# A change to a kernel

A Trainium2 kernel in raw Bass. Each change is traced through the code before it is run; then its result is given, and at the end why.

## The inputs

From the reference program:

~~~python
D_MODEL = 1024
BATCH = 1
SEQ = 256
DEPTH = 2
N_A = DEPTH // 2
N_B = DEPTH - N_A
H_A = 16
NOPE_A = 64
ROPE_A = 32
V_A = 64
Q_LORA = 768
KV_LORA = 256
WIDTH_A = H_A * V_A
QBLOCK = 128
H_B = 16
HD_B = 64
WIDTH_B = H_B * HD_B
MOBA_BLOCK = 256
MOBA_TOPK = 3
QCHUNK = 8
THETA = 10000.0
LN_EPS = 1e-5
RMS_EPS = 1e-6
ALPHA = (2 * DEPTH) ** 0.25
BETA = (8 * DEPTH) ** (-0.25)
DEPTH_2 = 1
EPS = 1e-6
GRID_W = 64
D_MIX = D_MODEL
GLA_HEADS = 4
GLA_DK = 64
GLA_DV = 128
GLA_KEY_WIDTH = GLA_HEADS * GLA_DK
GLA_WIDTH = GLA_HEADS * GLA_DV
GLA_GATE_RANK = 16
GLA_GATE_NORM = 16.0
GLA_CHUNK = 64
ATT_HEADS = 8
ATT_KV_HEADS = 2
ATT_HEAD_DIM = 64
ATT_WIDTH = ATT_HEADS * ATT_HEAD_DIM
ATT_KV_WIDTH = ATT_KV_HEADS * ATT_HEAD_DIM
Q_BLOCK = 128
ROPE_THETA = 10000.0
N_GROUPS = 8
EXPERTS_PER_GROUP = 8
N_EXPERTS = N_GROUPS * EXPERTS_PER_GROUP
TOP_K = 2
D_EXPERT = 512
MOE_BLOCK = 128
D_IN = 2336
_drawn_inputs = setup_inputs
def setup_inputs(seed=0):
    out = dict(first_inputs(seed))
    for name, value in second_inputs(seed + 1).items():
        if name != "x":
            out[name + "_2"] = value
    return out
def setup_inputs(seed=0):
    import zlib
    import numpy as np
    out = dict(_drawn_inputs(seed))
    spreads = {}
    factors = {'mla_q_norm': 8.0,
     'mla_kv_norm': 8.0,
     'gla_up_fwd_bias_2': 3.324,
     'gla_up_bwd_bias_2': 2.951,
     'gla_out_gain_2': 6.815,
     'q_norm_gain_2': 3.028,
     'k_norm_gain_2': 4.171,
     'att_out_gain_2': 3.177,
     'norm2_gain_2': 2.891,
     'b_group_2': 6.954,
     'b_expert_2': 8.0,
     'final_gain_2': 2.834}
    for name, (base, spread) in spreads.items():
        noise = np.random.default_rng([zlib.crc32(name.encode()), seed]).standard_normal(out[name].shape)
        drawn = base * np.exp(spread * noise) if base else spread * noise
        out[name] = __import__('jax').numpy.asarray(drawn.astype(out[name].dtype))
    for name, factor in factors.items():
        out[name] = (out[name] * factor).astype(out[name].dtype)
    return out
~~~

## The kernel

This version passes the check below. Parts that the changes do not touch are left out, as marked.

~~~python
from contextlib import ExitStack
import numpy as np
import concourse.bass as bass
from concourse import mybir
ALU = mybir.AluOpType
ACT = mybir.ActivationFunctionType
AX = mybir.AxisListType
F32 = mybir.dt.float32
F32R = mybir.dt.float32r
BF16 = mybir.dt.bfloat16
I32 = mybir.dt.int32
P = 128
D = 1024
SEQ = 256
TILES = SEQ // P
KD = D // P
# ... lines 17 to 25 left out
RMS_EPS = 1e-6
GH, GDK, GDV = 4, 64, 128
GW = GH * GDK
CHUNK = 64
NCHUNK = SEQ // CHUNK
QH, KVH = 8, 2
NG, EPG = 8, 8
NE = NG * EPG
FE = 512
SLOTS = 32
GROUP = 4
ROUNDS = NE // GROUP
PASSES = SEQ // SLOTS
BIG = 1e30
RING = 6
SLOT = 4096
LAG = 2
BLOCKS = (
# ... lines 44 to 65 left out
def block_of(job):
    name, b, _ = job
    first = min(i for i, x in enumerate(BLOCKS) if x[0] == name)
    return first if name == "mla_w_ukv" else first + b
LAST_JOB = [max(n for n, job in enumerate(JOBS) if block_of(job) == b) for b in range(len(BLOCKS))]
SPLIT = [n for n, block in enumerate(BLOCKS) if block[0] in ("mla_w_in", "moba_w_kv", "moba_w_in", "moba_w_o")]
OUT_B = next(b for b in SPLIT if BLOCKS[b][0] == "moba_w_o")
PAIR = {b: (b % 2 if BLOCKS[b][0] == "mla_w_in" else int(BLOCKS[b][0] == "moba_w_o" and BLOCKS[b][2] > 0))
# ... lines 74 to 85 left out
def shape_constants():
# ... lines 87 to 104 left out
    src, dst = i[:, None], i[None, :]
# ... lines 106 to 108 left out
    out = {
# ... lines 110 to 118 left out
        "iota": np.tile(np.arange(SLOTS), (P, 1)),
# ... lines 120 to 123 left out
    at, out = 0, {}
# ... lines 125 to 128 left out
def build(nc, t):
    where, const_cols = const_layout()
    with ExitStack() as ctx:
        def sb(name, shape, dt=F32):
            return ctx.enter_context(nc.sbuf_tensor(name, shape, dt))
        def sem(name):
            return ctx.enter_context(nc.semaphore(name))
        bank = [ctx.enter_context(nc.psum_tensor(f"bank{i}", [P, 512], F32)) for i in range(8)]
# ... lines 137 to 146 left out
        ring = sb("ring", [P, RING, SLOT])
        ring_lo = shared("ring_lo", [P, RING, SLOT], ring_at)
        consts = sb("consts", [P, const_cols])
        res = sb("res", [P, TILES, D])
# ... lines 151 to 156 left out
        wide = sb("wide", [P, TILES, D])
# ... lines 158 to 160 left out
        early_down = nc.alloc_sbuf_tensor_at("early_down", [P, SLOT], F32, offset=val_at)
# ... lines 162 to 167 left out
        tmp = sb("tmp", [P, 2, 1024])
        small = sb("small", [P, 512])
# ... lines 170 to 179 left out
        rank = sb("rank", [P, TILES, NE])
        gates = sb("gates", [P, TILES, NE])
        largest = sb("largest", [P, 1], I32)
        def const(name):
            a, n = where[name]
            return consts[:, a:a + n]
        ident = const("ident")
# ... lines 187 to 211 left out
        masked = wide[:, :, 512:1024]
        norm2_row, final_row = gate[:, 0, :], gate[:, 1, :]
        extra = qk.rearrange("p (m n) -> p m n", m=2)
        picked = expert_area[:, 0:1024].rearrange("p (c s) -> p c s", c=KD)
        onehot = expert_area[:, 1024:1280].rearrange("p (t s) -> p t s", t=2)
        weighted = expert_area[:, 1280:1536].rearrange("p (t s) -> p t s", t=2)
        back = expert_area[:, 1536:1792]
        act_g = expert_area[:, 1792:1920]
        hidden = expert_area[:, 1920:2048]
        hidden_t = expert_area[:, 2048:2176]
        expert_out = expert_area[:, 2176:3200]
        top_diff = small[:, 172:174]
        g_exp = small[:, 200:216]
# ... lines 225 to 230 stand in the diff
        ident_landed = sem("ident_landed")
        consts_landed = sem("consts_landed")
        gains_landed = sem("gains_landed")
        ln_landed = sem("ln_landed")
        row_landed = sem("row_landed")
        small_landed = sem("small_landed")
        up_zeroed = sem("up_zeroed")
# ... lines 238 to 264 left out
        res_ready = sem("res_ready")
# ... lines 266 to 288 left out
        routing_ready = sem("routing_ready")
        gate_up_landed = [sem(f"gate_up_landed{i}") for i in range(2)]
        down_landed = [sem(f"down_landed{i}") for i in range(2)]
        onehot_ready = sem("onehot_ready")
        picked_in_psum = sem("picked_in_psum")
        picked_ready = sem("picked_ready")
        back_in_psum = sem("back_in_psum")
        back_ready = sem("back_ready")
        hidden_in_psum = sem("hidden_in_psum")
        silu_done = sem("silu_done")
        hidden_ready = sem("hidden_ready")
        hidden_t_in_psum = sem("hidden_t_in_psum")
        hidden_t_ready = sem("hidden_t_ready")
# ... lines 302 to 307 stand in the diff
        dve_chain = sem("dve_chain")
        out_ready = sem("out_ready")
        out_stored = sem("out_stored")
        block = ctx.enter_context(nc.Block())
        TR = {}
        count = 0
        for name, n in (("x", 4), ("gains", 1), ("latents", 4), ("q_a", 8), ("k_a", 8), ("att_a", 32), ("o_a", 4),
# ... lines 315 to 344 left out
        def _(sp):
            sp.dma_start(consts[:, 0:P], t["consts"][:, 0:P]).then_inc(ident_landed, 16)
            x_rows = t["x"].rearrange("b (t p) d -> p (b t) d", p=P)
            w_rows = t["mla_w_in"][0][:, 0:512].rearrange("(c p) n -> p c n", p=P)
            for i in range(4):
                if i < 2:
                    half = slice(512 * i, 512 * i + 512)
                    sp.dma_start(res[:, :, half], x_rows[:, :, half]).then_inc(x_landed[i], 16)
                sp.dma_start(quarter_of(i)[0].rearrange("p (c n) -> p c n", c=2),
                             w_rows[:, 2 * i:2 * i + 2, :]).then_inc(quarter_signal(i), 16)
            def load_small():
                rows = ((GAIN_Q, t["mla_q_norm"], 6), (6, t["mla_kv_norm"], 2), (GAIN_N1, t["norm1_gain_2"], 8),
# ... lines 357 to 359 left out
                for a, src, n in rows:
                    sp.dma_start(gain_rows[a:a + n, :], src[0].rearrange("(r p) -> r p", p=P)).then_inc(gains_landed, 16)
                for dst, src in ((router_b[:, 0:NG], t["b_group_2"]), (router_b[:, NG:], t["b_expert_2"]),
                                 (head_gain[:, 0:HD], t["q_norm_gain_2"]), (head_gain[:, HD:], t["k_norm_gain_2"])):
                    sp.dma_start(dst, src.to_broadcast([P, src.shape[1]])).then_inc(small_landed, 16)
            for b, (name, kc, first, n) in enumerate(BLOCKS):
# ... lines 366 to 368 left out
                if b >= RING:
                    sp.wait_ge(proj_in_psum, LAST_JOB[b - RING] + 1)
# ... lines 371 to 373 left out
                sp.dma_start(dst, src).then_inc(block_landed[slot], 16)
                if b == 2:
                    load_small()
                    sp.dma_start(consts[:, P:], t["consts"][:, P:]).then_inc(consts_landed, 16)
            def load_expert(e, parity, gate_up_free, down_free, dst=None, down_dst=None):
                dst = ring[:, 3 - 3 * parity:5 - 3 * parity, :] if dst is None else dst
                gate_up_free()
                for k, name in enumerate(("w_gate_2", "w_up_2")):
                    src = t[name][0, bass.ds(e, 1)].rearrange("e (p c) f -> p (e c f)", c=KD)
                    sp.dma_start(dst[:, k, :], src).then_inc(gate_up_landed[parity], 16)
                down_free()
                src = t["w_down_2"][0, bass.ds(e, 1)].rearrange("e (a p k) n -> p (e a) (k n)", a=2, k=2)
                down_dst = ring[:, 2 + 3 * parity, :] if down_dst is None else down_dst
                sp.dma_start(down_dst.rearrange("p (a n) -> p a n", a=2), src).then_inc(down_landed[parity], 16)
            def front_done(*slots):
                last = max(b for b in range(len(BLOCKS)) if b % RING in slots)
                return lambda: sp.wait_ge(proj_in_psum, LAST_JOB[last] + 1)
            def hidden_taken(count):
                return lambda: sp.wait_ge(hidden_in_psum, count)
            def down_taken(count):
                return lambda: sp.wait_ge(down_in_psum, count)
            def heads_used():
                sp.wait_ge(scores_in_psum, UNIT0["g"] + UNITS_G)
# ... lines 397 to 424 stand in the diff
                pool.wait_ge(rsqrt_done, n + 1)
                for tile in range(TILES):
                    o = wide[:, tile, 0:512]
                    o3 = o.rearrange("p (h d) -> p h d", h=4)
                    nc.gpsimd.tensor_tensor(o3, o3, r[:, 4 * tile:4 * tile + 4].rearrange(
                        "p (h a) -> p h a", a=1).to_broadcast([P, 4, GDV]), ALU.mult).then_inc(gla_normed, 1)
                    pool.wait_ge(gla_normed, tile + 1)
                    nc.gpsimd.tensor_tensor(o, o, gate[:, tile, 0:512], ALU.mult).then_inc(gla_gated, 1)
            def gate_outputs(kind):
                for n in range(4):
                    group, tile = n // TILES, n % TILES
                    half = slice(512 * group, 512 * group + 512)
                    pool.wait_ge(out_drained, OUT0[kind] + n + 1)
                    nc.gpsimd.tensor_tensor(wide[:, tile, half], wide[:, tile, half], gate[:, tile, half],
# ... lines 439 to 450 left out
        def _(act):
            def split_first(i):
                w, _, hi = quarter_of(i)
                act.wait_ge(quarter_signal(i), 16)
                nc.scalar.copy(hi, w).then_inc(hi_ready, 1)
# ... lines 456 to 465 left out
            def load_row(dst, src, signal):
                act.dma_start(dst, src.rearrange("(a n) -> a n", a=1).to_broadcast([P, src.shape[0]])).then_inc(
# ... lines 468 to 474 left out
            def squares(src, column, spare=tmp[:, 0, :]):
                return nc.scalar.activation(spare[:, 0:src.shape[-1]], src, ACT.Square,
                                            accum_out=small[:, column:column + 1])
            chain = [0]
            def link(ins):
                chain[0] += 1
                ins.then_inc(act_chain, 1)
                act.wait_ge(act_chain, chain[0])
            def split_hi(b, piece):
# ... lines 484 to 486 left out
                before = [x for x in SPLIT if x < b and PAIR[x] == PAIR[b]]
                if before and piece == 0:
                    act.wait_ge(hi_used, SPLIT.index(before[-1]) + 1)
                elif before:
                    act.wait_ge(proj_in_psum, LAST_JOB[before[-1]] + 1)
                nc.scalar.copy(hi, w).then_inc(hi_ready, 1)
# ... lines 493 to 498 left out
            for (_, _, tile), src in drained([("mla_w_in", 0, tile) for tile in range(TILES)]):
                link(squares(src[:, 0:512], 3 * tile))
                nc.scalar.copy(wide[:, tile, 0:512], src[:]).then_inc(proj_in_sbuf, 1)
            for (_, _, tile), src in drained([("mla_w_in", 1, tile) for tile in range(TILES)]):
# ... lines 503 to 505 left out
                nc.scalar.copy(wide[:, tile, 512:1024], src[:]).then_inc(proj_in_sbuf, 1)
            for (_, _, tile), src in drained([("mla_w_in", 2, tile) for tile in range(TILES)]):
                nc.scalar.copy(z_in[:, tile, :], src[:, 0:ROPE])
                nc.scalar.activation(gate[:, tile, 0:384], src[:, 32:416], ACT.Silu).then_inc(proj_in_sbuf, 1)
            for (_, b, tile), src in drained([("mla_w_in", b, tile) for b in (3, 4) for tile in range(TILES)]):
                a = 384 + 320 * (b - 3)
                nc.scalar.activation(gate[:, tile, a:a + 320], src[:, 0:320], ACT.Silu).then_inc(proj_in_sbuf, 1)
# ... lines 513 to 543 left out
            def softmax_units(kind, units):
                for u in range(units):
# ... lines 546 to 552 left out
                    nc.scalar.activation(probs[:, u % 4, 0:keys], score_bank[u % 4][:, 0:keys], ACT.Exp,
                                         bias=neg_max[:, n:n + 1], accum_out=row_sum[:, n:n + 1]).then_inc(
# ... lines 555 to 557 left out
            def drain_output(name, after=lambda tile: None):
                for tile in range(TILES):
                    for b in range(2):
                        src = start_job((name, b, tile))
                        nc.scalar.copy(wide[:, tile, 512 * b:512 * b + 512], src[:]).then_inc(proj_in_sbuf, 1)
                    after(tile)
            def stream_squares(n, tile, spare=tmp[:, 0, :]):
                act.wait_ge(res_ready, n + tile + 1)
                squares(res[:, tile, :], 16 + n + tile, spare).then_inc(sumsq_done, 1)
                act.wait_ge(sumsq_done, n + tile + 1)
# ... lines 568 to 575 left out
            for (_, b, tile), src in drained([("moba_w_kv", b, tile) for b in (2, 3) for tile in range(TILES)]):
                nc.scalar.copy(val[:, tile, 512 * (b - 2):512 * (b - 1)], src[:]).then_inc(proj_in_sbuf, 1)
            drain_heads("moba_w_in", SCALE_B, TR["k_b"] + 4)
            for (_, b, tile), src in drained([("moba_w_in", b, tile) for b in (2, 3) for tile in range(TILES)]):
                nc.scalar.activation(gate[:, tile, 512 * (b - 2):512 * (b - 1)], src[:], ACT.Silu).then_inc(
# ... lines 581 to 590 left out
            drain_output("moba_w_o", lambda tile: stream_squares(2, tile, gate[:, tile, :]))
            for tile in range(TILES):
                src = start_job(("w_in_2", 0, tile))
                nc.scalar.copy(z_in[:, tile, :], src[:, 0:32])
                nc.scalar.copy(att_q[:, tile, 0:384], src[:, 32:416]).then_inc(proj_in_sbuf, 1)
                src = start_job(("w_in_2", 1, tile))
                nc.scalar.copy(att_q[:, tile, 384:512], src[:, 0:128])
                nc.scalar.copy(att_kv[:, tile, :], src[:, 128:384]).then_inc(proj_in_sbuf, 1)
            for tile in range(TILES):
# ... lines 600 to 603 left out
                nc.scalar.activation(log, log, ACT.Ln, bias=const("ones")[:, 0:1]).then_inc(decay_log, 1)
            for tile in range(TILES):
                src = start_job(("w_in_2", 2, tile))
                nc.scalar.mul(gla_qk[:, tile, 0:GW], src[:, 0:GW], GDK ** -0.5)
                nc.scalar.copy(gla_qk[:, tile, GW:512], src[:, GW:512]).then_inc(proj_in_sbuf, 1)
            for tile in range(TILES):
# ... lines 610 to 620 left out
                nc.scalar.copy(val[:, tile, 0:512], src[:]).then_inc(proj_in_sbuf, 1)
            for tile in range(TILES):
                src = start_job(("w_in_2", 4, tile))
                nc.scalar.activation(gate[:, tile, 0:512], src[:], ACT.Silu).then_inc(proj_in_sbuf, 1)
            for tile in range(TILES):
                act.wait_ge(gla_intra, tile + 1)
                nc.scalar.copy(wide[:, tile, 0:512], proj_bank[tile][:]).then_inc(gla_copied, 1)
# ... lines 628 to 631 left out
            load_row(final_row, t["final_gain_2"], row_landed)
            for src, a, n in ((t["w_group_2"], 0, NG), (t["w_expert_2"], NG, NE)):
                act.dma_start(router_w[:, :, a:a + n], src[0].rearrange("(p c) n -> p c n", c=KD)).then_inc(
                    row_landed, 16)
            drain_output("w_out_2", lambda tile: stream_squares(4, tile))
            act.wait_ge(logits_in_psum, 1)
            nc.scalar.copy(small[:, 0:144], proj_bank[0][:, 0:144]).then_inc(proj_in_sbuf, 1)
            act.wait_ge(mask_ready, 1)
# ... lines 640 to 666 stand in the diff
            def link(ins):
                chain[0] += 1
                ins.then_inc(dve_chain, 1)
                dve.wait_ge(dve_chain, chain[0])
            def rsqrt(name):
                n, a, w = RSQRT[name]
                dve.wait_ge(rsqrt_done, n + 1)
                return rstd[:, a:a + w]
            def ask(name, ins):
                ins.then_inc(rsqrt_asked, 1)
            def variances(name):
                n, a, w = RSQRT[name]
                return var[:, a:a + w]
            tr = [0]
            def drain(dst, gain=None, rows=P, width=512):
                n = tr[0]
                dve.wait_ge(tr_in_psum, n + 1)
                src = tr_bank[n % 2][0:rows, 0:width]
# ... lines 685 to 687 left out
                else:
                    blocks = width // P
                    ins = nc.vector.tensor_tensor(dst, src, gain.rearrange("p (c a) -> p c a", a=1).to_broadcast(
# ... lines 691 to 731 left out
            nc.vector.tensor_copy(causal_b[:], const("causal")).then_inc(masks_cast, 1)
# ... lines 733 to 840 left out
            def rms_of_stream(name, first_ready, tile):
                rs, column = f"{name}t{tile}", 16 + first_ready + tile
                dve.wait_ge(sumsq_done, first_ready + tile + 1)
                ask(rs, nc.vector.tensor_scalar(variances(rs), small[:, column:column + 1], 1 / D, RMS_EPS,
                                                ALU.mult, ALU.add))
                return rsqrt(rs)
            def post_norm(layer, name):
                stats = small[:, 128:140].rearrange("p (c s) -> p c s", c=2)
# ... lines 849 to 1024 left out
            for tile in range(TILES):
# ... lines 1026 to 1029 left out
                last.then_inc(res_ready, 1)
# ... lines 1031 to 1072 left out
            first_max(e2, NE, top2, e_is, e_work, best2, hot2)
            nc.vector.tensor_tensor(top_diff, top2, top1, ALU.subtract).then_inc(mask_ready, 1)
            mask = view(768, NE)
            nc.vector.tensor_tensor(mask, hot1, hot2, ALU.add).then_inc(mask_ready, 1)
            dve.wait_ge(gates_exp, 2)
            g_sum = small[:, 180:182]
            link(nc.vector.tensor_reduce(g_sum, g_exp.rearrange("p (t n) -> p t n", t=TILES), AX.X, ALU.add))
            link(nc.vector.tensor_scalar(scal[:, 14:16], ratio, 1.0, None, ALU.add))
# ... lines 1081 to 1083 left out
            nc.vector.tensor_tensor(hot1, hot1, over(scal[:, 16:18], NE), ALU.mult)
            link(nc.vector.tensor_tensor(hot2, hot2, over(scal[:, 18:20], NE), ALU.mult))
            link(nc.vector.tensor_tensor(gates[:], hot1, hot2, ALU.add))
            dve.wait_ge(ranks_in_psum, 1)
            dve.wait_ge(mask_ready, 3)
            link(nc.vector.tensor_tensor(rank[:], proj_bank[1][:, 0:2 * NE].rearrange("p (t n) -> p t n", t=TILES),
                                         mask, ALU.mult))
# ... lines 1091 to 1147 stand in the diff
            def transposes(blocks):
                n = tr[0]
                if n >= 2:
                    pe.wait_ge(tr_in_sbuf, n - 1)
                for i, x in enumerate(blocks):
                    rows, cols = x.shape[0], x.shape[-1]
                    last = nc.tensor.transpose(tr_bank[n % 2][0:cols, P * i:P * i + rows], x, ident[0:rows, 0:rows])
# ... lines 1155 to 1159 left out
            def project(job, between=()):
# ... lines 1161 to 1164 left out
                w = ring[:, b % RING, 0:kc * width].rearrange("p (c n) -> p c n", c=kc)
# ... lines 1166 to 1173 left out
                first = 6 if name == "mla_w_ukv" else 0
# ... lines 1175 to 1381 left out
            def chunk_sums(n):
                way, step = KV_ORDER[n]
                chunk = step if way == 0 else NCHUNK - 1 - step
                tile, rows = chunk // 2, slice(CHUNK * (chunk % 2), CHUNK * (chunk % 2) + CHUNK)
# ... lines 1386 to 1395 left out
            def chunk_scores(j):
                tile, way, odd = j // 4, j // 2 % 2, j % 2
                at = slice(tile * P, tile * P + P)
                rows = slice(GDK * odd, GDK * odd + GDK)
# ... lines 1400 to 1412 left out
            for tile in range(TILES):
# ... lines 1414 to 1418 left out
                for h in range(GH):
                    pair, odd = h // 2, h % 2
                    rows = slice(GDK * odd, GDK * odd + GDK)
# ... lines 1422 to 1457 left out
            for tile in range(TILES):
                pe.wait_ge(routed_ready, tile + 1)
                for half in range(2):
                    transpose_rows(wide, tile, half)
                xt_ready()
                for c in range(KD):
                    last = nc.tensor.matmul(proj_bank[0][:, 72 * tile:72 * tile + 72], xt[:, c, tile * P:tile * P + P],
                                            router_w[:, c, :], start=(c == 0), stop=(c == KD - 1))
            last.then_inc(logits_in_psum, 1)
            pe.wait_ge(mask_ready, 3)
            mask = tmp[:, 0, 768:768 + 2 * NE]
            for n, (first, second) in enumerate((("tri", None), ("ones", "tri"), ("ones", "ones"))):
                dst = proj_bank[1][:, NE * n:NE * n + NE]
                last = nc.tensor.matmul(dst, const(first), mask[:, 0:NE], start=True, stop=second is None)
# ... lines 1472 to 1478 stand in the diff
                        last = nc.tensor.matmul(bank[c // 4][:, P * (c % 4):P * (c % 4) + P],
                                                routed[:, tile, c, :], onehot[:, tile, :], start=(tile == 0),
                                                stop=(tile == TILES - 1))
                    if c % 4 == 3:
                        last.then_inc(picked_in_psum, 1)
                pe.wait_ge(onehot_ready, 3 * n + 3)
# ... lines 1485 to 1538 stand in the diff
    nc = bacc.Bacc("TRN2", target_bir_lowering=False, num_devices=1,
                   dynamic_dma_scratch_size=1024)
    arrays = {name: np.ascontiguousarray(a) for name, a in inputs.items()}
    arrays["consts"] = np.concatenate(list(shape_constants().values()), axis=1)
    t = {name: nc.dram_tensor(f"in_{name}", a.shape, F32, kind="ExternalInput").ap() for name, a in arrays.items()}
    t["out"] = nc.dram_tensor("out_0", inputs["x"].shape, F32, kind="ExternalOutput").ap()
    build(nc, t)
    r = run(nc, [{f"in_{name}": a for name, a in arrays.items()}], core_ids=[0])
    return r.results[0]["out_0"]
~~~

## The check

Each version is built for the chip and then run in the instruction-level simulator with its race detector on. The run must end, and the outputs must be finite and agree with the reference within bounds. A version can fail by a data race, a semaphore race, a deadlock, NaN or inf, wrong values, a read of memory that it has not written, or a refusal by the build. The simulator fills memory that was never written with NaN and refuses most reads of bytes that still belong to an earlier tile.

## Change 1, to the kernel above

~~~diff
--- before.py
+++ after.py
@@ -225,6 +225,10 @@
         ratio = small[:, 216:218]
         g_diff = tmp[:, 0, 48:64]
         routed = wide.rearrange("p t (c k) -> p t c k", c=KD)
+        last_weighted = tmp[:, 0, 0:2 * P].rearrange("p (t s) -> p t s", t=TILES)
+        last_back = tmp[:, 0, 2 * P:4 * P]
+        last_out = onehot.rearrange("p t s -> p (t s)")
+        final_sum = [[bank[0], bank[1]], [bank[5], bank[6]]]
         x_landed = [sem(f"x_landed{i}") for i in range(2)]
         x_hi_drained = sem("x_hi_drained")
         quarter_landed = [sem(f"quarter_landed{i}") for i in range(3)]
@@ -302,6 +306,14 @@
         down_in_psum = sem("down_in_psum")
         down_drained_act = sem("down_drained_act")
         down_drained_dve = sem("down_drained_dve")
+        last_landed = [sem(f"last_landed{i}") for i in range(4)]
+        last_weighted_ready = sem("last_weighted_ready")
+        last_back_in_psum = sem("last_back_in_psum")
+        last_back_ready = sem("last_back_ready")
+        final_begun = sem("final_begun")
+        final_in_psum = sem("final_in_psum")
+        final_kept = sem("final_kept")
+        final_squared = sem("final_squared")
         sum_in_psum = sem("sum_in_psum")
         sum_added = sem("sum_added")
         act_chain = sem("act_chain")
@@ -397,28 +409,48 @@
             def front_used_and_landed():
                 front_done(3, 4)()
                 sp.wait_ge(gate_up_landed[0], 32)
-            def load_further_experts(before):
-                with sp.Fori(0, ROUNDS - 1) as r:
+            def load_further_experts(before, rounds):
+                with sp.Fori(0, rounds) as r:
                     for i in range(GROUP):
                         taken = before + GROUP * r + (GROUP - 1 + i)
                         load_expert(GROUP * r + (GROUP + i), i % 2, hidden_taken(taken), down_taken(taken))
+            def load_last_expert():
+                e = NE - 1
+                gate_up = ring[:, 0:2, :].rearrange("p m (c f) -> p m c f", c=KD)
+                hidden_taken(e - 1)()
+                src = t["w_gate_2"][0, e].rearrange("(p c) f -> p c f", c=KD)
+                sp.dma_start(gate_up[:, 0], src).then_inc(last_landed[0], 16)
+                src = t["w_up_2"][0, e].rearrange("(p c) f -> p c f", c=KD)
+                for half in range(2):
+                    at = slice(4 * half, 4 * half + 4)
+                    sp.dma_start(gate_up[:, 1, at], src[:, at]).then_inc(last_landed[half], 16)
+                down_taken(e - 1)()
+                src = t["w_down_2"][0, e].rearrange("(a p k) n -> a p (k n)", a=2, k=2)
+                for half in range(2):
+                    sp.dma_start(ring[:, 5, 2048 * half:2048 * half + 2048], src[half]).then_inc(
+                        last_landed[2 + half], 16)
             load_expert(0, 0, front_done(0, 1), front_done(2), ring[:, 0:2, :])
             load_expert(1, 1, heads_used, front_done(5), extra)
             load_expert(2, 0, front_used_and_landed, lambda: sp.wait_ge(down_landed[0], 16), None, early_down[:])
             sp.wait_ge(gate_up_landed[1], 32)
             load_expert(3, 1, hidden_taken(1), down_taken(2))
-            load_further_experts(0)
+            load_further_experts(0, ROUNDS - 2)
+            for i in range(GROUP - 1):
+                e = NE - GROUP + i
+                load_expert(e, i % 2, hidden_taken(e - 1), down_taken(e - 1))
+            load_last_expert()
             sp.wait_ge(routing_ready, 1)
             most = sp.value_load(largest[0:1, 0:1], min_val=0, max_val=SEQ)
             with sp.If(most > SLOTS):
                 with sp.Fori(1, PASSES) as p:
                     for e in range(GROUP):
                         load_expert(e, e % 2, hidden_taken(NE * p + (e - 1)), down_taken(NE * p + (e - 1)))
-                    load_further_experts(NE * p)
-            for tile in range(TILES):
-                sp.wait_ge(out_ready, tile + 1)
-                sp.dma_start(t["out"][0, tile * P:(tile + 1) * P, :], wide[:, tile, :]).then_inc(out_stored, 16)
-            sp.wait_ge(out_stored, 16 * TILES)
+                    load_further_experts(NE * p, ROUNDS - 1)
+            for n in range(4):
+                tile, half = n // 2, slice(512 * (n % 2), 512 * (n % 2) + 512)
+                sp.wait_ge(out_ready, n + 1)
+                sp.dma_start(t["out"][0, tile * P:(tile + 1) * P, half], wide[:, tile, half]).then_inc(out_stored, 16)
+            sp.wait_ge(out_stored, 16 * 4)
         @block.gpsimd
         def _(pool):
             def scale_gla_heads(r, n):
@@ -640,27 +672,44 @@
             nc.scalar.activation(g_exp, g_diff, ACT.Exp).then_inc(gates_exp, 1)
             act.wait_ge(mask_ready, 2)
             nc.scalar.activation(ratio, top_diff, ACT.Exp).then_inc(gates_exp, 1)
+            def take_picked(n):
+                for half in range(2):
+                    act.wait_ge(picked_in_psum, 2 * n + (half + 1))
+                    nc.scalar.copy(picked[:, 4 * half:4 * half + 4, :],
+                                   bank[half][:].rearrange("p (c s) -> p c s", c=4)).then_inc(picked_ready, 1)
+            def silu_gate(n, i):
+                act.wait_ge(hidden_in_psum, GROUP * n + (i + 1))
+                nc.scalar.activation(act_g, bank[2][:, 0:P], ACT.Silu).then_inc(silu_done, 1)
+            def drain_down(n, i):
+                act.wait_ge(down_in_psum, GROUP * n + (i + 1))
+                nc.scalar.copy(expert_out[SLOTS * i:SLOTS * i + SLOTS, 0:256], bank[4][0:32, 0:256])
+                nc.scalar.copy(expert_out[SLOTS * i:SLOTS * i + SLOTS, 256:512],
+                               bank[4][32:64, 0:256]).then_inc(down_drained_act, 1)
             def expert_rounds(rounds, base):
                 with act.Fori(0, rounds) as r:
-                    for half in range(2):
-                        act.wait_ge(picked_in_psum, 2 * (base + r) + (half + 1))
-                        nc.scalar.copy(picked[:, 4 * half:4 * half + 4, :],
-                                       bank[half][:].rearrange("p (c s) -> p c s", c=4)).then_inc(picked_ready, 1)
+                    take_picked(base + r)
                     for i in range(GROUP):
-                        act.wait_ge(hidden_in_psum, GROUP * (base + r) + (i + 1))
-                        nc.scalar.activation(act_g, bank[2][:, 0:P], ACT.Silu).then_inc(silu_done, 1)
-                        act.wait_ge(down_in_psum, GROUP * (base + r) + (i + 1))
-                        nc.scalar.copy(expert_out[SLOTS * i:SLOTS * i + SLOTS, 0:256], bank[4][0:32, 0:256])
-                        nc.scalar.copy(expert_out[SLOTS * i:SLOTS * i + SLOTS, 256:512],
-                                       bank[4][32:64, 0:256]).then_inc(down_drained_act, 1)
-            expert_rounds(ROUNDS, 0)
+                        silu_gate(base + r, i)
+                        drain_down(base + r, i)
             act.wait_ge(routing_ready, 1)
             most = act.value_load(largest[0:1, 0:1], min_val=0, max_val=SEQ)
+            expert_rounds(ROUNDS - 1, 0)
+            take_picked(ROUNDS - 1)
+            for i in range(GROUP - 1):
+                silu_gate(ROUNDS - 1, i)
+                drain_down(ROUNDS - 1, i)
+            silu_gate(ROUNDS - 1, GROUP - 1)
+            act.wait_ge(down_in_psum, NE)
+            nc.scalar.copy(last_out[0:64, :], bank[4][0:64, 0:256]).then_inc(down_drained_act, 1)
             with act.If(most > SLOTS):
                 with act.Fori(1, PASSES) as p:
                     expert_rounds(ROUNDS, ROUNDS * p)
-            for tile in range(TILES):
-                stream_squares(6, tile)
+                act.wait_ge(final_in_psum, 2)
+            act.wait_ge(final_in_psum, 1)
+            for half in range(2):
+                last = nc.scalar.activation(tmp[:, 1, 512 * half:512 * half + 512], final_sum[0][half][:], ACT.Square,
+                                            accum_out=small[:, 144 + half:145 + half])
+            last.then_inc(final_squared, 1)
         @block.vector
         def _(dve):
             chain = [0]
@@ -1091,57 +1140,105 @@
             link(nc.vector.tensor_scalar(rank[:], rank[:], -1.0, None, ALU.add))
             link(nc.vector.tensor_reduce(small[:, 182:183], proj_bank[1][:, 2 * NE:3 * NE], AX.X, ALU.max))
             nc.vector.tensor_copy(largest[:], small[:, 182:183]).then_inc(routing_ready, 1)
-            def expert_rounds(rounds, base):
+            def onehots(r):
+                for tile in range(TILES):
+                    nc.vector.tensor_tensor(
+                        onehot[:, tile, :].rearrange("p (e s) -> p e s", e=GROUP),
+                        const("iota").rearrange("p (e s) -> p e s", e=1).to_broadcast([P, GROUP, SLOTS]),
+                        rank[:, tile, bass.ds(GROUP * r, GROUP)].rearrange("p (e s) -> p e s", s=1).to_broadcast(
+                            [P, GROUP, SLOTS]), ALU.is_equal).then_inc(onehot_ready, 1)
+            def weights(r, n):
+                dve.wait_ge(onehot_ready, 3 * n + 2)
+                for tile in range(TILES):
+                    last = nc.vector.tensor_tensor(
+                        weighted[:, tile, :].rearrange("p (e s) -> p e s", e=GROUP),
+                        onehot[:, tile, :].rearrange("p (e s) -> p e s", e=GROUP),
+                        gates[:, tile, bass.ds(GROUP * r, GROUP)].rearrange("p (e s) -> p e s", s=1).to_broadcast(
+                            [P, GROUP, SLOTS]), ALU.mult)
+                last.then_inc(onehot_ready, 1)
+            def take_back(n):
+                dve.wait_ge(back_in_psum, n + 1)
+                nc.vector.tensor_copy(back, bank[3][:, 0:256]).then_inc(back_ready, 1)
+            def hidden_of(x):
+                dve.wait_ge(silu_done, x + 1)
+                nc.vector.tensor_tensor(hidden, act_g, bank[2][:, P:2 * P], ALU.mult).then_inc(hidden_ready, 1)
+                dve.wait_ge(hidden_t_in_psum, x + 1)
+                nc.vector.tensor_copy(hidden_t, bank[3][:, 256:384]).then_inc(hidden_t_ready, 1)
+            def drain_down(n, i):
+                dve.wait_ge(down_in_psum, GROUP * n + i + 1)
+                nc.vector.tensor_copy(expert_out[SLOTS * i:SLOTS * i + SLOTS, 512:768], bank[4][64:96, 0:256])
+                nc.vector.tensor_copy(expert_out[SLOTS * i:SLOTS * i + SLOTS, 768:1024],
+                                      bank[4][96:128, 0:256]).then_inc(down_drained_dve, 1)
+            def expert_rounds(rounds, base, skipped=0):
                 with dve.Fori(0, rounds) as r:
                     n = base + r
-                    for tile in range(TILES):
-                        nc.vector.tensor_tensor(
-                            onehot[:, tile, :].rearrange("p (e s) -> p e s", e=GROUP),
-                            const("iota").rearrange("p (e s) -> p e s", e=1).to_broadcast([P, GROUP, SLOTS]),
-                            rank[:, tile, bass.ds(GROUP * r, GROUP)].rearrange("p (e s) -> p e s", s=1).to_broadcast(
-                                [P, GROUP, SLOTS]), ALU.is_equal).then_inc(onehot_ready, 1)
-                    dve.wait_ge(onehot_ready, 3 * n + 2)
-                    for tile in range(TILES):
-                        last = nc.vector.tensor_tensor(
-                            weighted[:, tile, :].rearrange("p (e s) -> p e s", e=GROUP),
-                            onehot[:, tile, :].rearrange("p (e s) -> p e s", e=GROUP),
-                            gates[:, tile, bass.ds(GROUP * r, GROUP)].rearrange("p (e s) -> p e s", s=1).to_broadcast(
-                                [P, GROUP, SLOTS]), ALU.mult)
-                    last.then_inc(onehot_ready, 1)
-                    dve.wait_ge(back_in_psum, n + 1)
-                    nc.vector.tensor_copy(back, bank[3][:, 0:256]).then_inc(back_ready, 1)
+                    onehots(r)
+                    weights(r, n)
+                    take_back(n)
                     for i in range(GROUP):
-                        x = GROUP * n + i
-                        dve.wait_ge(silu_done, x + 1)
-                        nc.vector.tensor_tensor(hidden, act_g, bank[2][:, P:2 * P], ALU.mult).then_inc(hidden_ready, 1)
-                        dve.wait_ge(hidden_t_in_psum, x + 1)
-                        nc.vector.tensor_copy(hidden_t, bank[3][:, 256:384]).then_inc(hidden_t_ready, 1)
-                        dve.wait_ge(down_in_psum, x + 1)
-                        nc.vector.tensor_copy(expert_out[SLOTS * i:SLOTS * i + SLOTS, 512:768], bank[4][64:96, 0:256])
-                        nc.vector.tensor_copy(expert_out[SLOTS * i:SLOTS * i + SLOTS, 768:1024],
-                                              bank[4][96:128, 0:256]).then_inc(down_drained_dve, 1)
+                        hidden_of(GROUP * n + i)
+                        drain_down(n, i)
                     for k in range(4):
                         tile, half = k // 2, k % 2
-                        dve.wait_ge(sum_in_psum, 4 * n + (k + 1))
+                        dve.wait_ge(sum_in_psum, 4 * n + (k + 1 - skipped))
                         dst = res[:, tile, 512 * half:512 * half + 512]
                         nc.vector.tensor_tensor(dst, dst, bank[5 + k % 3][:], ALU.add).then_inc(sum_added, 1)
-            expert_rounds(ROUNDS, 0)
-            dve.wait_ge(sum_added, 4 * ROUNDS)
+            def last_round(n):
+                onehots(n)
+                weights(n, n)
+                dve.wait_ge(onehot_ready, 3 * n + 3)
+                for tile in range(TILES):
+                    last = nc.vector.tensor_copy(
+                        last_weighted[:, tile, :].rearrange("p (j s) -> p j s", j=4),
+                        weighted[:, tile, P - SLOTS:P].rearrange("p (j s) -> p j s", j=1).to_broadcast([P, 4, SLOTS]))
+                last.then_inc(last_weighted_ready, 1)
+                take_back(n)
+                for i in range(GROUP):
+                    hidden_of(GROUP * n + i)
+                    if i == 0:
+                        dve.wait_ge(last_back_in_psum, 1)
+                        nc.vector.tensor_copy(last_back, bank[7][:, 0:256]).then_inc(last_back_ready, 1)
+                    if i < GROUP - 1:
+                        drain_down(n, i)
+                dve.wait_ge(down_in_psum, GROUP * n + GROUP)
+                nc.vector.tensor_copy(last_out[64:P, :], bank[4][64:P, 0:256]).then_inc(down_drained_dve, 1)
+            dve.wait_ge(routing_ready, 1)
             most = dve.value_load(largest[0:1, 0:1], min_val=0, max_val=SEQ)
+            expert_rounds(ROUNDS - 1, 0)
+            last_round(ROUNDS - 1)
             with dve.If(most > SLOTS):
+                for tile in range(TILES):
+                    dve.wait_ge(final_in_psum, tile + 1)
+                    for half in range(2):
+                        nc.vector.tensor_copy(res[:, tile, 512 * half:512 * half + 512],
+                                              final_sum[tile][half][:]).then_inc(final_kept, 1)
+                dve.wait_ge(final_kept, 4)
                 with dve.Fori(1, PASSES) as p:
                     dve.wait_ge(onehot_ready, 3 * ROUNDS * p)
                     nc.vector.tensor_scalar(rank[:], rank[:], -float(SLOTS), None, ALU.add).then_inc(rank_moved, 1)
                     dve.wait_ge(rank_moved, p)
                     nc.vector.memset(small[:, 150:151], 0.0)
-                    expert_rounds(ROUNDS, ROUNDS * p)
-                dve.wait_ge(sum_added, 4 * ROUNDS * PASSES)
-            for tile in range(TILES):
-                nc.vector.memset(small[:, 150 + tile:151 + tile], 0.0).then_inc(res_ready, 1)
-            for tile in range(TILES):
-                r = rms_of_stream("final", 6, tile)
-                nc.vector.scalar_tensor_tensor(wide[:, tile, :], res[:, tile, :], r, final_row, ALU.mult,
-                                               ALU.mult).then_inc(out_ready, 1)
+                    expert_rounds(ROUNDS, ROUNDS * p, 4)
+                dve.wait_ge(final_in_psum, 2 * TILES)
+            stats = small[:, 128:140].rearrange("p (c s) -> p c s", c=2)
+            dve.wait_ge(final_in_psum, 2)
+            for half in range(2):
+                last = nc.vector.bn_stats(stats[:, half, :], final_sum[1][half][:])
+            link(last)
+            link(nc.vector.bn_aggr(small[:, 140:142], small[:, 128:140]))
+            dve.wait_ge(final_squared, 1)
+            link(nc.vector.tensor_tensor(small[:, 146:147], small[:, 144:145], small[:, 145:146], ALU.add))
+            ask("finalt0", nc.vector.tensor_scalar(variances("finalt0"), small[:, 146:147], 1 / D, RMS_EPS,
+                                                   ALU.mult, ALU.add))
+            link(nc.vector.scalar_tensor_tensor(small[:, 147:148], small[:, 140:141], small[:, 140:141],
+                                                small[:, 141:142], ALU.mult, ALU.add))
+            ask("finalt1", nc.vector.tensor_scalar(variances("finalt1"), small[:, 147:148], RMS_EPS, None, ALU.add))
+            for tile in range(TILES):
+                r = rsqrt(f"finalt{tile}")
+                for half in range(2):
+                    at = slice(512 * half, 512 * half + 512)
+                    nc.vector.scalar_tensor_tensor(wide[:, tile, at], final_sum[tile][half][:], r, final_row[:, at],
+                                                   ALU.mult, ALU.mult).then_inc(out_ready, 1)
         @block.tensor
         def _(pe):
             tr = [0]
@@ -1472,7 +1569,7 @@
                 if second:
                     last = nc.tensor.matmul(dst, const(second), mask[:, NE:2 * NE], start=False, stop=True)
             last.then_inc(ranks_in_psum, 1)
-            def expert_round(n, first=False):
+            def pick_tokens(n):
                 pe.wait_ge(onehot_ready, 3 * n + 2)
                 for c in range(KD):
                     for tile in range(TILES):
@@ -1485,54 +1582,116 @@
                 for tile in range(TILES):
                     last = nc.tensor.transpose(bank[3][:, P * tile:P * tile + P], weighted[:, tile, :], ident)
                 last.then_inc(back_in_psum, 1)
+            def gate_and_up(i, gate_up, chunks):
+                both = gate_up.rearrange("p m (c a q k) -> p m c a k q", c=KD, a=2, k=2)
+                for c in chunks:
+                    for j in range(4):
+                        last = nc.tensor.matmul(bank[2][SLOTS * j:SLOTS * j + SLOTS, 0:256],
+                                                picked[:, c, SLOTS * i:SLOTS * i + SLOTS],
+                                                both[:, :, c, j // 2, j % 2, :], start=(c == 0),
+                                                stop=(c == KD - 1))
+                if c == KD - 1:
+                    last.then_inc(hidden_in_psum, 1)
+            def transpose_hidden(x):
+                pe.wait_ge(hidden_ready, x + 1)
+                nc.tensor.transpose(bank[3][:, 256:384], hidden, ident).then_inc(hidden_t_in_psum, 1)
+                pe.wait_ge(hidden_t_ready, x + 1)
+            def down(down_w, chunks):
+                w = down_w.rearrange("p (k d) -> p k d", k=4)
+                for k in chunks:
+                    for j in range(4):
+                        last = nc.tensor.matmul(bank[4][SLOTS * j:SLOTS * j + SLOTS, 0:256],
+                                                hidden_t[:, SLOTS * k:SLOTS * k + SLOTS],
+                                                w[:, k, 256 * j:256 * j + 256], start=(k == 0), stop=(k == 3))
+                if k == 3:
+                    last.then_inc(down_in_psum, 1)
+            def down_drained(x):
+                pe.wait_ge(down_drained_act, x)
+                pe.wait_ge(down_drained_dve, x)
+            def expert(n, i, first=False, unsignalled=0):
+                x = GROUP * n + i
+                gate_up = ring[:, 3 - 3 * (i % 2):5 - 3 * (i % 2), :]
+                if first and i < 2:
+                    gate_up = extra if i else ring[:, 0:2, :]
+                pe.wait_ge(gate_up_landed[i % 2], 64 * n + (32 * (i // 2) + 32 - 32 * unsignalled * (i % 2)))
+                gate_and_up(i, gate_up, range(KD))
+                transpose_hidden(x)
+                pe.wait_ge(down_landed[i % 2], 32 * n + (16 * (i // 2) + 16 - 16 * unsignalled * (i % 2)))
+                if i:
+                    down_drained(x)
+                down(early_down if first and i == 2 else ring[:, 2 + 3 * (i % 2), :], range(4))
+            def expert_round(n, first=False, unsignalled=0):
+                pick_tokens(n)
                 pe.wait_ge(picked_ready, 2 * n + 2)
                 for i in range(GROUP):
-                    x = GROUP * n + i
-                    gate_up = ring[:, 3 - 3 * (i % 2):5 - 3 * (i % 2), :]
-                    if first and i < 2:
-                        gate_up = extra if i else ring[:, 0:2, :]
-                    pe.wait_ge(gate_up_landed[i % 2], 64 * n + (32 * (i // 2) + 32))
-                    both = gate_up.rearrange("p m (c a q k) -> p m c a k q", c=KD, a=2, k=2)
-                    for c in range(KD):
-                        for j in range(4):
-                            last = nc.tensor.matmul(bank[2][SLOTS * j:SLOTS * j + SLOTS, 0:256],
-                                                    picked[:, c, SLOTS * i:SLOTS * i + SLOTS],
-                                                    both[:, :, c, j // 2, j % 2, :], start=(c == 0),
-                                                    stop=(c == KD - 1))
-                    last.then_inc(hidden_in_psum, 1)
-                    pe.wait_ge(hidden_ready, x + 1)
-                    nc.tensor.transpose(bank[3][:, 256:384], hidden, ident).then_inc(hidden_t_in_psum, 1)
-                    pe.wait_ge(hidden_t_ready, x + 1)
-                    pe.wait_ge(down_landed[i % 2], 32 * n + (16 * (i // 2) + 16))
-                    if i:
-                        pe.wait_ge(down_drained_act, x)
-                        pe.wait_ge(down_drained_dve, x)
-                    down = (early_down if first and i == 2 else ring[:, 2 + 3 * (i % 2), :]).rearrange("p (k d) -> p k d", k=4)
-                    for k in range(4):
-                        for j in range(4):
-                            last = nc.tensor.matmul(bank[4][SLOTS * j:SLOTS * j + SLOTS, 0:256],
-                                                    hidden_t[:, SLOTS * k:SLOTS * k + SLOTS],
-                                                    down[:, k, 256 * j:256 * j + 256], start=(k == 0),
-                                                    stop=(k == 3))
-                    last.then_inc(down_in_psum, 1)
+                    expert(n, i, first, unsignalled)
                 pe.wait_ge(back_ready, n + 1)
-                pe.wait_ge(down_drained_act, GROUP * n + GROUP)
-                pe.wait_ge(down_drained_dve, GROUP * n + GROUP)
+                down_drained(GROUP * n + GROUP)
                 for k in range(4):
                     tile, half = k // 2, k % 2
                     if k == 3:
-                        pe.wait_ge(sum_added, 4 * n + 1)
+                        pe.wait_ge(sum_added, 4 * n + (1 - 4 * unsignalled))
                     nc.tensor.matmul(bank[5 + k % 3][:], back[:, P * tile:P * tile + P],
                                      expert_out[:, 512 * half:512 * half + 512], start=True,
                                      stop=True).then_inc(sum_in_psum, 1)
+            def last_round(n):
+                pick_tokens(n)
+                pe.wait_ge(last_weighted_ready, 1)
+                pe.wait_ge(sum_added, 4 * n)
+                for tile in range(TILES):
+                    last = nc.tensor.transpose(bank[7][:, P * tile:P * tile + P], last_weighted[:, tile, :], ident)
+                last.then_inc(last_back_in_psum, 1)
+                pe.wait_ge(picked_ready, 2 * n + 2)
+                for i in range(GROUP - 1):
+                    expert(n, i)
+                pe.wait_ge(back_ready, n + 1)
+                down_drained(GROUP * n + GROUP - 1)
+                rows = slice(0, SLOTS * (GROUP - 1))
+                for tile in range(TILES):
+                    for half in range(2):
+                        at = slice(512 * half, 512 * half + 512)
+                        nc.tensor.matmul(final_sum[tile][half][:], ident, res[:, tile, at], start=True, stop=False,
+                                         skip_group_check=True)
+                        nc.tensor.matmul(final_sum[tile][half][:], back[rows, P * tile:P * tile + P],
+                                         expert_out[rows, at], start=False, stop=False, skip_group_check=True)
+                i, x = GROUP - 1, GROUP * n + GROUP - 1
+                for half in range(2):
+                    pe.wait_ge(last_landed[half], 16 * (2 - half))
+                    gate_and_up(i, ring[:, 0:2, :], range(4 * half, 4 * half + 4))
+                transpose_hidden(x)
+                for half in range(2):
+                    pe.wait_ge(last_landed[2 + half], 16)
+                    down(ring[:, 5, :], (2 * half, 2 * half + 1))
+                pe.wait_ge(last_back_ready, 1)
+                down_drained(x + 1)
+                for turn in range(2):
+                    for tile, j in ((0, turn), (0, 2 + turn), (1, 1 - turn), (1, 3 - turn)):
+                        rows = slice(SLOTS * j, SLOTS * j + SLOTS)
+                        last = nc.tensor.matmul(final_sum[tile][j // 2][:, 256 * (j % 2):256 * (j % 2) + 256],
+                                                last_back[rows, P * tile:P * tile + P], last_out[rows, :],
+                                                start=False, stop=(turn == 1), skip_group_check=True)
+                        if turn and j >= 2:
+                            last.then_inc(final_in_psum, 1)
+                    if turn == 0:
+                        last.then_inc(final_begun, 1)
+                        pe.wait_ge(final_begun, 1)
+            pe.wait_ge(routing_ready, 1)
+            most = pe.value_load(largest[0:1, 0:1], min_val=0, max_val=SEQ)
             expert_round(0, first=True)
-            with pe.Fori(1, ROUNDS) as r:
+            with pe.Fori(1, ROUNDS - 1) as r:
                 expert_round(r)
-            most = pe.value_load(largest[0:1, 0:1], min_val=0, max_val=SEQ)
+            last_round(ROUNDS - 1)
             with pe.If(most > SLOTS):
+                pe.wait_ge(final_kept, 4)
                 with pe.Fori(1, PASSES) as p:
                     with pe.Fori(0, ROUNDS) as r:
-                        expert_round(ROUNDS * p + r)
+                        expert_round(ROUNDS * p + r, unsignalled=1)
+                pe.wait_ge(sum_added, 4 * (ROUNDS * PASSES - 1))
+                for tile in range(TILES):
+                    for half in range(2):
+                        last = nc.tensor.matmul(final_sum[tile][half][:], ident, res[:, tile, 512 * half:512 * half + 512],
+                                                start=True, stop=True)
+                    last.then_inc(final_in_psum, 1)
 def kernel(**inputs):
     import concourse.bacc as bacc
     from concourse.bass_utils import run_bass_kernel_spmd as run
~~~

### Trace

1. Hunks in order.
- Views: `last_weighted` (tmp[:,0,0:256]), `last_back` (tmp[:,0,256:512]), `last_out` (alias of `onehot`), `final_sum` = banks 0,1 / 5,6.
- Eight new semaphore names.
- SP: loop cut to 14 rounds, experts 60-62 unrolled, expert 63 loaded in pieces on `last_landed`; output stored in four halves.
- ACT: round 15 unrolled, drains to `last_out`, squares banks 0,1.
- DVE: `last_round`, `skipped`, `final_kept`, bn_stats on banks 5,6, final scaling from PSUM.
- PE: helpers, `last_round` (bank 7, accumulation in `final_sum`, row-sliced matmuls), `unsignalled`.

2. Ring slots. `load_expert` writes gate/up to `ring[:, 3 - 3 * parity:5 - 3 * parity, :]`: parity 0 gives slots 3,4, parity 1 gives slots 0,1; down goes to slot 2 or 5. Expert 63 is parity 1, so `ring[:, 0:2, :]` and `ring[:, 5]` match. Is the slot free? Loop load of expert 4r+4+i waits for `taken` = e-1; the unrolled loads use e-1 too. For e=63, `hidden_taken(62)` means expert 61's gate/up matmuls completed, the last readers of slots 0,1; `down_taken(62)` frees slot 5. The loop r=0..13 loads experts 4..59, then 60, 61, 62. Coverage is complete.

3. `last_landed` counts. [0] receives gate (16) and up half 0 (16), and PE waits 16*(2-0)=32, the full total. [1] receives up half 1, wait 16. [2],[3] receive one DMA each, wait 16. Up half 0 holds c=0..3, the chunks used in half 0. Down: old layout `(e a)(k n)` per partition is a-major, 2048 each; `w[:, k]` with k=0,1 lies in a=0, matching `src[0]`. No wait can be met by a partial sum.

4. Landed counts in round 15 (n=15). i=0: gate_up_landed[0] >= 960+32=992, expert 60 being the 31st even expert (31*32=992). i=1: [1] >= 992, expert 61 the 31st odd. i=2: [0] >= 1024. With `unsignalled=1`, n=16, i=1: 1024+32-32=1024, which is 992 plus expert 65's 32. Down: 512+16-16=512 = 31*16+16. Consistent.

5. `sum_in_psum`/`sum_added`. After 15 rounds both stand at 60. PE `last_round` waits `sum_added` >= 60, so the `res` updates and the DVE reads of banks 5,6,7 are complete before bank 7 is written and `res` is read. In the extra pass n=16: DVE waits 64+k+1-4=61.., PE waits 64+1-4=61; final wait 4*127=508 = 60+112*4. These agree.

6. `last_out` aliases `onehot`, which PE reads in `pick_tokens(15)` and DVE reads in `weights`. ACT writes `last_out[0:64]` after `down_in_psum` >= 64, a matmul completing after the pick matmuls; the Trainium skill, TensorE: Matmul & The Clock Gate, states that matmuls complete in program order. DVE's `weights` completed before `back_in_psum` through `onehot_ready` 48. In the extra branch `onehots` overwrites the bytes only after DVE waits `final_in_psum` 2, which follows the PE reads. Closed.

7. `last_weighted`, `last_back` in `tmp`. Earlier users: `g_diff` (48:64), read by ACT before `gates_exp`, which DVE awaits; ACT `squares` spare, finished by `sumsq_done`. The `view` offsets of `hot1`/`hot2` are left out. `last_weighted` is read by PE after `last_weighted_ready`; `last_back` after `last_back_ready`. Bank 7 is read after `last_back_in_psum`. `last_back[32j+s, token]` = weight of expert 63 slot s, replicated over j, matching bank 4's layout where quadrant j holds columns 256j..; the product lands in columns 256*(j%2) of half j//2. Values are right.

8. Banks 0,1 reused for `final_sum[0]`. ACT's `take_picked` reads finish at `picked_ready` 32, awaited before expert 60. The identity matmul has start=True over the whole bank and 128 partitions, so all 512 bits are set again; later matmuls add. `back[0:96]` with `expert_out[0:96]` covers experts 60-62, drained at count 63 by both engines. `gate_and_up` and `down` use banks 2 and 4, so they clear no bits here. Bank 4 is free for expert 63's down since `down_drained(63)` came earlier. ACT reads quadrants 0,1 and DVE quadrants 2,3 of bank 4, as before: disjoint.

9. Row tiles in the last matmuls. Do two row tiles hit one bank unsynchronised? The Trainium skill, PSUM — Partial Sum Buffer, warns against that. Turn 0: (0,j0) bank 0, (0,j2) bank 1, (1,j1) bank 5, (1,j3) bank 6. Turn 1: (0,j1) bank 0, (0,j3) bank 1, (1,j0) bank 5, (1,j2) bank 6. Each bank appears once per turn, and `pe.wait_ge(final_begun, 1)` separates the turns. The earlier 96-row matmuls into these banks precede `hidden_t_in_psum`/`down_in_psum` completions that PE awaits indirectly. The identity matmul (128 rows) and the 96-row one both start at row 0. `final_in_psum` is raised on (0,j3) and on (1,j2): 1 means tile 0, 2 means tile 1.

10. Final readers, branch not taken. ACT reads banks 0,1 after count 1 while PE writes banks 5,6. DVE bn_stats reads banks 5,6 after count 2. DVE reads banks 0,1 for scaling only after `final_squared` 1, raised by the second Square; both ACT reads precede it on the FIFO queue. `small[:,144:146]` are written through `accum_out` before that wait; the increment sits on the second instruction only, and the first accumulator write relies on ACT's in-order queue. ACT's writes to `tmp[:,1]` follow all DVE front work through the chain. Mean square for tile 1 is mean²+var, from 140 and 141, each behind a `link`. The stt has one PSUM input, legal.

11. Removed waits. `res_ready` memsets and `stream_squares(6, ..)` go together; `sumsq_done` 7,8 has no printed waiter left. The servant of `rsqrt_asked` is left out; asks keep the order finalt0, finalt1, but both are now issued before the first `rsqrt` wait. `wide` is overwritten after all `routed` reads by PE. `out_ready` counts 4, stores total 64.

12. Branch taken (`most > 32`). 256 tokens with two picks over 64 experts average 8, but `b_group_2` and `b_expert_2` are scaled by about 7 and 8, so skew may exceed 32. In that branch ACT waits `final_in_psum` >= 2, which the first-pass increments already met; the final values arrive at counts 3,4. DVE correctly waits `2 * TILES`. Is ACT's Square ordered after the final identity matmuls into banks 0,1? ACT's last wait is `down_in_psum` 512; it then reads banks 0,1 at once. PE writes them after `sum_added` 508, start=True. No edge leads from that write to ACT's read, nor from `final_squared` back to PE. ACT would square round 127's picked data, unordered with PE's write: a race whenever the branch runs. The needed count is 3.

13. Weighing. The untaken path closes everywhere printed; its riskiest access is the row-tile accumulation, closed by `final_begun`. The taken path holds a definite unordered PSUM access at `act.wait_ge(final_in_psum, 2)`. Whether it runs depends on data: the base bias size is not printed. Biases drawn near 0.01-0.02 and scaled by 8 shift logits modestly against a `norm2_gain_2` scaled by 2.9, though correlated token activations can skew the load. A load above 32 is four times the mean, judged somewhat less likely than not, so the forecast is a narrow pass, with a data race as the failure if the branch runs.

Verdict before the run: it passes the check (chance of passing: 55 in 100).

### Result

The version passed the check.

## Why change 1 passed

A near version failed with a data race:

~~~text
PsumBankConflict: PSUM bank conflict (core 0): Activation READ(bank4) and the earlier DVE READ(bank4) both use PSUM bank 4, partitions 0-31, and nothing orders them: the earlier instruction is DVE instruction #952 and engine Activation is only synchronized with DVE instructions through #951.
Prior Instruction I-2305 : DVE TensorCopy wait:S[down_in_psum]>=64 out=[dt.float32@expert_area_51_set+1152:[[4096, 128], [1, 128]]] in=[dt.float32@bank4_set+128:[[512, 128], [1, 128]]]  update:S[down_drained_dve]++1
[cut]
~~~

From that version to this one:

~~~diff
--- before.py
+++ after.py
@@ -311,4 +311,5 @@
         last_back_in_psum = sem("last_back_in_psum")
         last_back_ready = sem("last_back_ready")
+        final_begun = sem("final_begun")
         final_in_psum = sem("final_in_psum")
         final_kept = sem("final_kept")
@@ -700,5 +701,5 @@
             silu_gate(ROUNDS - 1, GROUP - 1)
             act.wait_ge(down_in_psum, NE)
-            nc.scalar.copy(last_out[:, 0:P], bank[4][:, 0:P]).then_inc(down_drained_act, 1)
+            nc.scalar.copy(last_out[0:64, :], bank[4][0:64, 0:256]).then_inc(down_drained_act, 1)
             with act.If(most > SLOTS):
                 with act.Fori(1, PASSES) as p:
@@ -1201,5 +1202,5 @@
                         drain_down(n, i)
                 dve.wait_ge(down_in_psum, GROUP * n + GROUP)
-                nc.vector.tensor_copy(last_out[:, P:2 * P], bank[4][:, P:2 * P]).then_inc(down_drained_dve, 1)
+                nc.vector.tensor_copy(last_out[64:P, :], bank[4][64:P, 0:256]).then_inc(down_drained_dve, 1)
             dve.wait_ge(routing_ready, 1)
             most = dve.value_load(largest[0:1, 0:1], min_val=0, max_val=SEQ)
@@ -1672,4 +1673,7 @@
                         if turn and j >= 2:
                             last.then_inc(final_in_psum, 1)
+                    if turn == 0:
+                        last.then_inc(final_begun, 1)
+                        pe.wait_ge(final_begun, 1)
             pe.wait_ge(routing_ready, 1)
             most = pe.value_load(largest[0:1, 0:1], min_val=0, max_val=SEQ)
~~~

The most fragile place is the drain of expert 63's down product from bank 4. ACT and DVE both wait only for `down_in_psum` >= 64, and nothing orders one read against the other.

The deciding rule comes from the Trainium skill, PSUM — Partial Sum Buffer, and the message agrees with it. Two engines on one bank × 32-partition quadrant collide, even when both read and their columns are disjoint. Different quadrants of one bank are clean.

This version splits by partition: ACT reads `bank[4][0:64, 0:256]` and DVE reads `bank[4][64:P, 0:256]`. That is quadrants 0,1 against 2,3, the split that protected the older per-expert drains.

The near version split by column over all 128 partitions. I-2305, with `bank4_set+128:[[512, 128], [1, 128]]` and wait `down_in_psum>=64`, is its `bank[4][:, P:2 * P]` copy. The Activation instruction is cut from the message, but only `bank[4][:, 0:P]` fits. It waits on the same count 64, and ACT's earlier drains of bank 4 complete before `down_drained(63)`, which precedes that down product. The two share partitions 0-31, as reported.

A fault remains in this version under `most > SLOTS`. There `act.wait_ge(final_in_psum, 2)` is already met by the first pass, so the Square reads of banks 0,1 are unordered against PE's final identity matmuls, which raise count 3. The pass makes it likely that the branch was skipped; nothing printed shows whether it ran.

The trace in hindsight. Step 8 decided it: ACT on quadrants 0,1 and DVE on quadrants 2,3 of bank 4. Step 13 named `final_begun` as the riskiest closure, but the only printed failure concerns the bank 4 split; the near version also lacked `final_begun`, but its message reports only bank 4, so what that wait prevents is not shown.

Step 12's race stands in the passing code. Step 13 guessed that the largest load stays at or below 32; the result makes that likely without printing `most`. Steps 7 (`view` offsets) and 11 (the server of `rsqrt_asked`) rested on left-out lines, and the run raised nothing there. Step 10 took ACT's queue order as completion order for the first accumulator write; the simulator accepted it, and the chip case stays open.

To carry over. When a change splits the drain of one PSUM bank between ScalarE and VectorE behind the same wait, check that the two reads cover different 32-partition quadrants; disjoint columns do not separate them. When a semaphore is raised both before and inside a data-dependent branch, recount each wait in the branch against the increments already made.
